# A change to a kernel

A Trainium2 kernel in raw Bass. Each change is traced through the code before it is run; then its result is given, and at the end why.

## The inputs

From the reference program:

~~~python
D_MODEL = 1024
BATCH = 1
SEQ = 256
DEPTH = 1
GRID_W = 64
CTX_LEN = 256
N_MIXERS = 2
N_HEADS = 16
HEAD_DIM = D_MODEL // N_HEADS
NA_MAX_ROWS = 8
NA_COLS = 16
POOL_SIZES = (2, 4, 8, 16)
N_POOL_GROUPS = len(POOL_SIZES)
POOL_GROUP_DIM = D_MODEL // N_POOL_GROUPS
N_EXPERTS = 32
TOP_K = 4
D_EXPERT = D_MODEL
SWIGLU_LIMIT = 7.0
SWIGLU_ALPHA = 1.702
RMS_EPS = 1e-6
N_ATTN_LAYERS = (DEPTH + N_MIXERS - 1) // N_MIXERS
N_POOL_LAYERS = DEPTH // N_MIXERS
kernel_name = 'hybrid_natten_pool_moe_dit'
_drawn_inputs = setup_inputs
def setup_inputs(seed: int = 0) -> dict:
    key = jax.random.key(seed)
    ks = jax.random.split(key, 20)
    f32 = jnp.float32
    D = D_MODEL
    nrm = lambda k, shape, s: jax.random.normal(k, shape, f32) * s
    return {
        'x': nrm(ks[0], (BATCH, SEQ, D), 1.0),
        'c': nrm(ks[1], (BATCH, D), 1.0),
        'ctx': nrm(ks[2], (BATCH, CTX_LEN, D), 1.0),
        'c_ctx': nrm(ks[3], (D,), 1.0),
        'ada_w': nrm(ks[4], (DEPTH, D, 6 * D), 0.5 * D ** -0.5),
        'ada_b': nrm(ks[5], (DEPTH, 6 * D), 0.02),
        'norm_g': 1.0 + nrm(ks[6], (DEPTH, 4, D), 0.05),
        'na_w_qkv': nrm(ks[7], (N_ATTN_LAYERS, D, 3 * D), D ** -0.5),
        'na_w_o': nrm(ks[8], (N_ATTN_LAYERS, D, D), D ** -0.5),
        'na_rpb': nrm(ks[9], (N_ATTN_LAYERS, N_HEADS, 2 * NA_MAX_ROWS - 1, 2 * NA_COLS - 1), 0.1),
        'pool_w': nrm(ks[10], (N_POOL_LAYERS, N_POOL_GROUPS, POOL_GROUP_DIM, POOL_GROUP_DIM), POOL_GROUP_DIM ** -0.5),
        'pool_b': nrm(ks[11], (N_POOL_LAYERS, N_POOL_GROUPS, POOL_GROUP_DIM), 0.02),
        'pool_scale': 1.0 + nrm(ks[12], (N_POOL_LAYERS, D), 0.1),
        'moe_w_router': nrm(ks[13], (DEPTH, D, N_EXPERTS), D ** -0.5),
        'moe_b_router': nrm(ks[14], (DEPTH, N_EXPERTS), 0.01),
        'moe_w_up': nrm(ks[15], (DEPTH, N_EXPERTS, D, 2 * D_EXPERT), D ** -0.5),
        'moe_b_up': nrm(ks[16], (DEPTH, N_EXPERTS, 2 * D_EXPERT), 0.02),
        'moe_w_down': nrm(ks[17], (DEPTH, N_EXPERTS, D_EXPERT, D), D_EXPERT ** -0.5),
        'moe_b_down': nrm(ks[18], (DEPTH, N_EXPERTS, D), 0.02),
    }
def setup_inputs(seed=0):
    import zlib
    import numpy as np
    out = dict(_drawn_inputs(seed))
    spreads = {}
    factors = {'na_rpb': 4.332, 'moe_b_up': 8.0, 'moe_b_down': 8.0, 'moe_b_router': 2.778}
    for name, (base, spread) in spreads.items():
        noise = np.random.default_rng([zlib.crc32(name.encode()), seed]).standard_normal(out[name].shape)
        drawn = base * np.exp(spread * noise) if base else spread * noise
        out[name] = __import__('jax').numpy.asarray(drawn.astype(out[name].dtype))
    for name, factor in factors.items():
        out[name] = (out[name] * factor).astype(out[name].dtype)
    return out
~~~

## The kernel

This version passes the check below. Parts that the changes do not touch are left out, as marked.

~~~python
from contextlib import ExitStack
import concourse.bass as bass
import numpy as np
from concourse import mybir
from concourse.alu_op_type import AluOpType as ALU
F32 = mybir.dt.float32
F32R = mybir.dt.float32r
BF16 = mybir.dt.bfloat16
I32 = mybir.dt.int32
ACT = mybir.ActivationFunctionType
AX = mybir.AxisListType
P = 128
D = 1024
TOK = 256
CTX = 256
KC = D // P
HEADS, HD = 16, 64
GRID_W, ROWS, WIN = 64, 4, 16
RPB_ROWS, RPB_COLS = 15, 31
E, TOPK = 32, 4
SLOTS = 64
TWICE = (6, 14, 22)
HALVES = (2, 4, 9, 11, 17, 19, 26, 28)
HALF_SLOTS = SLOTS // 2
# ... lines 25 to 28 left out
PLACE_OF = [p for p in range(FIXED_PLACES) for _ in range(2 if p in TWICE else 1)] + [FIXED_PLACES]
FIXED = len(PLACE_OF) - 1
NCOL = FIXED + 1 + MAX_EXTRA + 1
EPS = 1e-6
NEG = -1.0e30
NOT_A_LOGIT = -3.0e38
LIMIT, ALPHA = 7.0, 1.702
HALF = 512
RING = 12
ADA0, KK, VV, ADA1, WO = 0, 12, 16, 20, 28
EXP = ADA1 + 4
# ... lines 40 to 43 left out
ADA0_FREED = (2, 4, 7, 10)
Q_BANK = 4
# ... lines 46 to 53 stand in the diff
    with ExitStack() as st:
        def sb(name, shape, dt=F32):
            return st.enter_context(nc.sbuf_tensor(name, shape, dt))
        def also(name, shape):
            with nc.sbuf_tensor(name, shape, F32R) as tensor:
                return tensor
        def sem(name):
            return st.enter_context(nc.semaphore(name))
        pair = [st.enter_context(nc.psum_tensor(f"pair{i}", [P, 2, HALF], F32)) for i in range(4)]
        bank = [pair[i // 2][:, i % 2, :] for i in range(8)]
        ring_low = also("ring_low", [P, RING, 2048])
        ring = sb("ring", [P, RING, 2048])
# ... lines 66 to 73 stand in the diff
        hT = hT_mem[:, :].rearrange("p (k t) -> p k t", k=KC)
        oT = hT_mem[:, 0:2048].rearrange("p (k t) -> p k t", k=KC)
        acc = hT_mem[:, 2048:4096].rearrange("p (t d) -> p t d", t=2)
        kT = kT_mem[:, :].rearrange("p (k t) -> p k t", k=KC)
        x1 = extra[:, 0:2048].rearrange("p (t d) -> p t d", t=2)
        x1T = hT_mem[:, 2048:4096].rearrange("p (k t) -> p k t", k=KC)
        q_mem = sb("q_mem", [P, KC * TOK])
        qT = q_mem[:, :].rearrange("p (k t) -> p k t", k=KC)
# ... lines 82 to 103 left out
        late = sb("late", [P, 4 * D])
# ... lines 105 to 108 left out
        h_high = [m.rearrange("p (k t) -> p k t", k=2) for m in (mod_high[0], mod_high[1], mod_high[2], mod_high[3][:, :])]
        probs = [extra[:, 512 * i:512 * i + 512] for i in range(4)]
        mod_rows = [extra[:, 2048 + HALF * g:2048 + HALF * g + HALF] for g in range(2)]
        gain_high = late_high[:, 3 * D:4 * D]
        adab = sb("adab", [P, 2, HALF])
        gain_rows = adab
# ... lines 115 to 122 stand in the diff
        pick = pT_mem[:, 384:512].rearrange("p (t s) -> p t s", t=2)
        gT = pT_mem[0:E, 768:768 + TOK]
        comb = pT_mem[:, 512:768].rearrange("p (t a s) -> p t a s", t=2, a=2)
        w_high = [pT_high[:, :], gain_high]
        ident = sb("ident", [P, P])
        ones = sb("ones", [P, P])
# ... lines 129 to 136 stand in the diff
        ada_rows = sb("ada_rows", [2 * KC, P])
        scol, hcol = sb("scol", [P, 4, 2, 2]), sb("hcol", [P, 4, 2, 2])
# ... lines 139 to 144 left out
        nmax = sb("nmax", [P, 2, 2])
# ... lines 146 to 157 left out
        rT, count, first = tables[0:E, 0:TOK], tables[0:E, 259:260], tables[0:E, 260:261]
# ... lines 159 to 161 left out
        more = tables[0:E, 280:283]
        owner_fixed, owner_over, base_over, base_fixed = (tables[0:E, a:a + NCOL] for a in (704, 768, 832, 896))
        owner, base, place, inside = (tables[0:E, a:a + NCOL] for a in (320, 384, 448, 512))
# ... lines 165 to 173 left out
        turn = sb("turn", [E, NCOL])
        turn_rank = sb("turn_rank", [E, NCOL])
# ... lines 176 to 181 stand in the diff
        w_split, split_used = sem("w_split"), sem("split_used")
        in_g0, gcol_ready, cols_ready = sem("in_g0"), sem("gcol_ready"), sem("cols_ready")
        rowsT_done, mod_dve, mod_act = sem("rowsT_done"), sem("mod_dve"), sem("mod_act")
        in_c, in_adab, in_x, in_ctx = sem("in_c"), sem("in_adab"), sem("in_x"), sem("in_ctx")
        in_adab_rest = sem("in_adab_rest")
        in_router, in_gain, in_res = sem("in_router"), sem("in_gain"), sem("in_res")
# ... lines 188 to 194 stand in the diff
        adab_zero = sem("adab_zero")
        c_sig, c_silu, c_T, cond_ready = sem("c_sig"), sem("c_silu"), sem("c_T"), sem("cond_ready")
# ... lines 197 to 199 left out
        mod_ready, tr_done, tr_act = sem("mod_ready"), sem("tr_done"), sem("tr_act")
        proj_done, proj_act, proj_dve = sem("proj_done"), sem("proj_act"), sem("proj_dve")
        bias_ready, bias_used = sem("bias_ready"), sem("bias_used")
        s_done, max_ready, exp_ready = sem("s_done"), sem("max_ready"), sem("exp_ready")
        sum_inv, prob_ready, pT_done, pT_ready = sem("sum_inv"), sem("prob_ready"), sem("pT_done"), sem("pT_ready")
        o_done, o_ready = sem("o_done"), sem("o_ready")
# ... lines 206 to 234 left out
        def tiles(b):
            rows = HALF_SLOTS if isinstance(b, int) and b < FIXED and PLACE_OF[b] in HALVES else SLOTS
# ... lines 237 to 245 left out
        def expert_chunk(p, j):
            i = place_in_ring(PER * p + j) % BUFS
            if i == 3:
                return kT_mem[:, :]
            if i == 4:
                return tokens[:, :, :].rearrange("p a d -> p (a d)")
            if i == 8:
                return late[:, :]
            return ring[:, RING_PAIR[i]:RING_PAIR[i] + 2, :].rearrange("p s n -> p (s n)")
        def proj_here(eng, i):
            if i < 2 * KC:
                at, per = i - KC, KC
            else:
                at, per = i - 2 * KC, KC // 2
            if at % per == per - 1:
                eng.wait_ge(split_used, i + 1)
            else:
                eng.wait_ge(proj_done, KC // 2 + i - 8 + 1 - (0 if i < 2 * KC else 1 + at // per))
        def q_bank(b):
            return bank[Q_BANK + b][:, :]
        def step_chunk(s):
            return (QQ[s // 2] if s < KC else KK + (s - KC) // 2)
        def step_columns(s):
# ... lines 269 to 284 stand in the diff
            return k % 2
        def wchunk(n):
            return ring[:, slot_of(n), :]
        def wpair(n, i):
# ... lines 289 to 299 stand in the diff
        LAST_BANKS = ((6, 7), (0, 1))
        carried_rows = pair[3][:, :, :].rearrange("p a n -> p (a n)")
# ... lines 302 to 308 stand in the diff
        def _(sp):
            ada_k = ada_w[0].rearrange("(k p) n -> k p n", p=P)
# ... lines 311 to 313 left out
            def source(n):
# ... lines 315 to 318 left out
                if n < ADA1:
                    half, k4 = (n - VV) // 2, (n - VV) % 2
# ... lines 321 to 326 left out
            def load_modulation(x, i):
                n = ADA0_CHUNKS[x][i]
                rows = ada_w[0].rearrange("(i k p) n -> i p k n", p=P, k=4)[i]
                for kind in range(2):
                    c0 = D * kind + TOK * x
                    sp.dma_start(wpair(n, kind).rearrange("p (k c) -> p k c", k=4), rows[:, :, c0:c0 + TOK]).then_inc(slot_in[n % RING], 16)
            def load(n):
                if n in ADA2:
                    chain = group_of(n - RING)
                    sp.wait_ge(sums_done, sums_past(chain[chain.index(n - RING) + 1]))
                elif n >= RING:
                    sp.wait_ge(ring_free, n - RING + 1)
                src = source(n)
                dst = wchunk(n)
# ... lines 341 to 347 stand in the diff
                load(QQ[x_])
            sp.dma_start(tokens[:, 2:4, :], token_rows(ctx_in)).then_inc(in_ctx, 16)
# ... lines 350 to 373 stand in the diff
                    row = mod[2 * g + j // 2][:, HALF * (j % 2):HALF * (j % 2) + HALF]
                    for q in range(4):
                        sp.dma_start(row[32 * q:32 * q + 32, :], mod_rows[g][32 * j:32 * j + 32, :]).then_inc(in_mod[g], 16)
                for j in range(2):
                    at = 32 * j if g else 64 + 32 * j
                    sp.dma_start(ada_rows[KC * g + 4 * j:KC * g + 4 * j + 4, :],
                                 mod_rows[g][at:at + 1, :].rearrange("a (m p) -> a m p", p=P)).then_inc(in_rows, 16)
            def load_outside(pieces):
                rows = down_4k[0, 1].rearrange("p (k n) -> p k n", k=4)
                for k in pieces:
                    for n in range(1 if k < 3 else 2):
                        c = slice(HALF * n, HALF * n + HALF) if k == 3 else slice(0, D)
                        home = (hT_mem[:, 2048 + D * k:2048 + D * k + D] if k < 2 else bdown_mem if k == 2
# ... lines 387 to 413 stand in the diff
            sp.wait_ge(in_rows, 64)
            load_outside((2,))
            sp.wait_ge(bup_split, 1)
            sp.wait_ge(expert_in[0], 16)
            load_chunk(SECOND, 0, 1)
            for j in range(1, 3):
                sp.wait_ge(ring_free, ADA1 + 2 * j)
                sp.wait_ge(expert_in[j], 16)
# ... lines 422 to 425 left out
            sp.wait_ge(expert_in[3], 16)
# ... lines 427 to 437 left out
            with sp.Fori(FIXED, last_block) as b:
                e = sp.value_load(whose_i[0:1, bass.ds(b, 1)], min_val=0, max_val=E - 1)
                for j in range(PER - 1):
# ... lines 441 to 444 left out
                    for half, landed in enumerate((expert_in[j], last_up_in)):
                        n = slice(2 * D * half, 2 * D * half + 2 * D)
                        rows = up_2k[bass.ds(e, 1), j].rearrange("a p n -> (a p) n")
# ... lines 448 to 460 left out
        def _(pool):
# ... lines 462 to 467 left out
            g.iota(slot_no[:, :, :], [[0, 2], [1, SLOTS]], base=1, channel_multiplier=0,
                   allow_small_or_imprecise_dtypes=True).then_inc(consts, 1)
            pool.wait_ge(pool_step, 2)
            for j in range(4):
                pool.wait_ge(consts, 2 + j)
                g.iota(pmod[32 * j:32 * j + 32, :], [[0, 1]], base=0, channel_multiplier=1,
                       allow_small_or_imprecise_dtypes=True).then_inc(consts, 1)
            pool.wait_ge(consts, 6)
            g.iota(block_no[:, :], [[1, NCOL]], base=0, channel_multiplier=0,
                   allow_small_or_imprecise_dtypes=True).then_inc(consts, 1)
            pool.wait_ge(consts, 7)
            g.affine_select(out=ident[:, :], in_=ident[:, :], compare_op=ALU.not_equal, fill=1.0, base=0,
                            pattern=[[-1, P]], channel_multiplier=1).then_inc(consts, 1)
            g.affine_select(out=before[:, :], in_=ones[:, :], compare_op=ALU.is_gt, fill=0.0, base=0,
                            pattern=[[1, P]], channel_multiplier=-1).then_inc(consts, 1)
# ... lines 483 to 487 left out
            b0 = ada_b[0][0:2 * D].rearrange("(s x j n) -> s j x n", s=2, x=4, j=2)
            for r in range(2):
                for kind in range(2):
                    at = r + 64 * kind
                    pool.dma_start(adab[at:at + 33:32, 0, :].rearrange("j (x n) -> j x n", x=4), b0[kind]).then_inc(in_adab, 16)
# ... lines 493 to 524 stand in the diff
                pool.dma_start(gain_rows[32 * j:32 * j + 32, g_, :],
# ... lines 526 to 541 stand in the diff
            for k in range(2, 6):
# ... lines 543 to 546 left out
        def _(sc):
# ... lines 548 to 557 left out
            sc.wait_ge(in_x, 16)
# ... lines 559 to 562 left out
            s.activation(gcol[:, :], bank[1][:, 2 * KC:4 * KC], ACT.Copy).then_inc(gcol_ready, 1)
            s.activation(condT[:, :, 0:2], bank[1][:, 0:2 * KC].rearrange("p (r k) -> p k r", r=2),
                         ACT.Copy).then_inc(cond_ready, 1)
# ... lines 566 to 576 stand in the diff
                take_tokens(i)
# ... lines 578 to 580 left out
            s.activation(v_mem[:, :], ones[:, 0:1].to_broadcast([P, 4 * D]), ACT.Copy, scale=0.0).then_inc(v_zero, 1)
            sc.wait_ge(v_zero, 1)
            sc.dma_start(v_mem[0:1, :], ada_b[0][2 * D:6 * D].rearrange("(a n) -> a n", a=1)).then_inc(in_adab_rest, 16)
# ... lines 584 to 595 left out
            for b in range(0, KC // 2, 2):
                sc.wait_ge(proj_done, b + 1)
                s.activation(two_rows(b), backwards(q_bank(b)), ACT.Copy, scale=HD ** -0.5).then_inc(proj_act, 1)
            def round_weights(s_):
                chunk_here(sc, step_chunk(s_))
                sc.wait_ge(split_used, s_ - 1)
                slot, cols = step_columns(s_)
                s.activation(w_high[s_ % 2], ring[:, slot, cols], ACT.Copy).then_inc(w_rounded, 1)
            def take_projections(first):
                for i in range(first, first + (8 if first < 16 else 4), 2):
                    proj_here(sc, i)
                    if i < 16:
                        s.activation(kT[:, i - 8, :], bank[i % 8][:, :], ACT.Copy).then_inc(proj_act, 1)
                    else:
# ... lines 610 to 628 stand in the diff
            for s_ in range(2 * KC + 1, 2 * KC + 5):
                round_weights(s_)
            sc.wait_ge(sums_done, sums_past(32))
            take_projections(16)
            for s_ in range(2 * KC + 5, 3 * KC):
                round_weights(s_)
            for m in range(EARLY):
# ... lines 636 to 726 left out
        def _(ve):
            d = nc.vector
            steps = [0]
            def step(ins):
                ins.then_inc(dve_step, 1)
                steps[0] += 1
                ve.wait_ge(dve_step, steps[0])
# ... lines 734 to 775 left out
            def sum_rows(i):
                n = SUMS[i]
                chain = group_of(n)
                k = chain.index(n)
                chunk_here(ve, n)
                if k == 0:
                    ve.wait_ge(in_adab_rest, 16)
                    at = 0 if n == ADA1 else 2 * D
                    so_far = v_mem[:, at:at + 2 * D]
                else:
                    ve.wait_ge(sums_done, sums_past(chain[k - 1]))
                    so_far = wchunk(chain[k - 1])
                d.scalar_tensor_tensor(wchunk(n), wchunk(n), condT[:, k, 0:1], so_far, ALU.mult, ALU.add).then_inc(sums_done, 1)
            def add_rows(x_):
# ... lines 790 to 792 left out
                d.tensor_tensor(adab[:, 0, n], bank[x_ % 2][:, n], adab[:, 0, n], ALU.add).then_inc(rows_ready, 1)
            def take_columns(x_):
# ... lines 795 to 800 left out
                for part in range(2):
                    d.scalar_tensor_tensor(scol[:, x_, :, part], cols[:, 2:4, part], 1.0, gains, ALU.add, ALU.mult).then_inc(cols_ready, 1)
                    d.tensor_copy(hcol[:, x_, :, part], cols[:, 0:2, part]).then_inc(cols_ready, 1)
# ... lines 804 to 822 stand in the diff
                if s >= 2:
                    ve.wait_ge(split_used, s - 1)
                slot, cols = step_columns(s)
                w = ring[:, slot, cols]
                if s < KC + 2:
                    step(d.tensor_copy(w_high[s % 2], w))
                else:
                    ve.wait_ge(w_rounded, s - KC - 1)
                d.tensor_tensor(ring_low[:, slot, cols], w, w_high[s % 2], ALU.subtract).then_inc(w_split, 1)
# ... lines 832 to 872 left out
            split_weights(7)
# ... lines 874 to 876 left out
            split_weights(8)
# ... lines 878 to 904 stand in the diff
                    ins = d.scalar_tensor_tensor(mod_rows[1], bank[7][:, :], one_more[:, 0:1], gain_rows[:, 1, :],
                                                 ALU.add, ALU.mult)
                ins.then_inc(mod_rows_ready, 1)
            def scores(m):
                p, t = m // 2, m % 2
# ... lines 910 to 921 stand in the diff
                    ve.wait_ge(prob_ready, 2 * m - 2)
# ... lines 923 to 942 stand in the diff
                    make_mod_rows(BC_AT.index(m - 1))
            invert(DUOS - 1)
            take_o(HEADS // 2 - 2)
            take_o(HEADS // 2 - 1)
            def scale_router():
# ... lines 948 to 950 left out
                d.tensor_tensor(wr2, wr[:, :, :], scale2_col.unsqueeze(2).to_broadcast([P, KC, E]), ALU.mult).then_inc(wr_ready, 1)
                step(d.tensor_tensor(wr_shift, wr[:, :, :], shift2_col.unsqueeze(2).to_broadcast([P, KC, E]), ALU.mult))
                d.tensor_scalar(ident4, slot_no[:, 0, 0:E], pmod[:, 0:1], 1.0, ALU.subtract, ALU.is_equal)
                d.tensor_reduce(wr_sum, wr_shift.rearrange("p k e -> p e k"), AX.X, ALU.add).then_inc(wr_ready, 1)
# ... lines 955 to 1141 left out
        def _(pe):
# ... lines 1143 to 1188 left out
            def parts_of(s):
                k = s % KC
                pe.wait_ge(w_split, s + 1)
                if s < KC:
                    pe.wait_ge(x_split, k // 2 + 1)
                elif s < 2 * KC:
                    pe.wait_ge(ctx_split, k // 2 + 1)
                slot, cols = step_columns(s)
                w_parts = ring_low[:, slot, cols], w_high[s % 2], w_high[s % 2]
                h_parts = h_high[k // 2][:, k % 2, :], h_high[k // 2][:, k % 2, :], hT_low[:, k, :]
                return list(enumerate(zip(w_parts, h_parts)))
            def query_step(k, tiles=range(KC)):
                parts = parts_of(k)
                if k == 0:
                    pe.wait_ge(tr_act, 4)
                    for b in range(KC // 2):
# ... lines 1205 to 1212 stand in the diff
                        last.then_inc(split_used, 1)
                    if k == KC - 1 and i % 2 == 1:
                        mm(q_bank(i // 2), zeros[:, 0:P], zeros[:, P:P + HALF], start=False, stop=True).then_inc(proj_done, 1)
# ... lines 1216 to 1250 left out
            def value_step(s):
                half, k2 = (s - 2 * KC) // 4, (s - 2 * KC) % 4
# ... lines 1253 to 1255 left out
                for k in (2 * k2, 2 * k2 + 1):
                    c = slice(HALF * (k % 2), HALF * (k % 2) + HALF)
                    for t in range(4):
# ... lines 1259 to 1267 left out
                        if t == 3 and k % 2 == 1:
                            last.then_inc(split_used, 1)
                        elif k == KC - 1:
                            last.then_inc(proj_done, 1)
            def score(m):
                p, t = m // 2, m % 2
                if m >= 2:
# ... lines 1275 to 1302 stand in the diff
            pe.wait_ge(proj_dve, 8)
            for m in range(EARLY):
# ... lines 1305 to 1307 left out
            for m in range(DUOS):
# ... lines 1309 to 1315 left out
                if m == BC_AT[0]:
                    pe.wait_ge(sums_done, sums_past(ADA1 + KC - 1))
                    sum_partitions(ADA1 + KC - 1)
# ... lines 1319 to 1322 left out
                if m >= 2:
                    mix(m - 2)
# ... lines 1325 to 1331 stand in the diff
                    for k in range(KC):
                        if t == 0 and i == 0 and k % 2 == 0:
# ... lines 1334 to 1336 left out
                        last = mm(bank[4 + 2 * t + i][:, :], oT[:, k, P * t:P * t + P],
                                  wpair(WO, k)[:, HALF * i:HALF * i + HALF], start=k == 0, stop=k == KC - 1)
# ... lines 1339 to 1450 left out
            def block_step(b, p, is_first=False, is_again=False, is_last=True):
                parts, rows, cols = tiles(b)
# ... lines 1453 to 1468 left out
                def add_bias(half):
                    for n in range(parts):
                        ins = mm(up_out(half, n), bsel[:, 0:rows], up_columns(bup_parts, half, n),
                                 start=not is_first, stop=False)
                        if (half, n) == (0, 0) and not (is_first or is_again):
                            ins.then_inc(ring_free, 1)
                def chunk_arrived(j):
# ... lines 1476 to 1487 stand in the diff
                if not is_first:
# ... lines 1489 to 1567 left out
            def is_fixed(b):
                return isinstance(b, int)
# ... lines 1570 to 1597 left out
~~~

## The check

Each version is built for the chip and then run in the instruction-level simulator with its race detector on. The run must end, and the outputs must be finite and agree with the reference within bounds. A version can fail by a data race, a semaphore race, a deadlock, NaN or inf, wrong values, a read of memory that it has not written, or a refusal by the build. The simulator fills memory that was never written with NaN and refuses most reads of bytes that still belong to an earlier tile.

## Change 1, to the kernel above

~~~diff
--- before.py
+++ after.py
@@ -46,8 +46,13 @@
 PER, UPS = 6, 4
 BUFS = 9
 OUTSIDE = PER - 1
+IN_HALVES = ((1, 4), (2, 3))
 RING_PAIR = {0: 6, 1: 8, 2: 4, 5: 10, 6: 0, 7: 2}
-BIAS_SLOTS, BIAS_ROWS = 10, 6
+COL_TILE, KEY_COLS = GRID_W // 2, GRID_W // 2 + WIN // 2
+BIAS_SLOTS, BIAS_KEYS = 12, KEY_COLS * ROWS
+SIDE = (KEY_COLS - COL_TILE) * ROWS
+KEYS = BIAS_KEYS + CTX
+BIAS_SPAN = (ROWS - 1) * RPB_COLS + KEY_COLS + WIN // 2
 SUMS_AT = 5
 def build(nc, x, c, ctx_in, c_ctx, ada_w, ada_b, norm_g, w_qkv, w_o, rpb, w_router, b_router,
           w_up, b_up, w_down, b_down, out):
@@ -66,8 +71,8 @@
         kT_mem = sb("kT_mem", [P, KC * 512])
         tokens = sb("tokens", [P, 4, D])
         extra = sb("extra", [P, 3 * D])
-        bias = tokens[:, :, :].rearrange("p a d -> p (a d)")[:, 0:BIAS_SLOTS * BIAS_ROWS * GRID_W].rearrange(
-            "p (b c) -> p b c", c=BIAS_ROWS * GRID_W)
+        bias = tokens[:, :, :].rearrange("p a d -> p (a d)")[:, 0:BIAS_SLOTS * 2 * BIAS_KEYS].rearrange(
+            "p (b t c) -> p b t c", t=2, c=BIAS_KEYS)
         hT_low_mem = also("hT_low", [P, KC * 512])
         hT_low = hT_low_mem[:, :].rearrange("p (k t) -> p k t", k=KC)
         hT_mem = sb("hT_mem", [P, KC * 512])
@@ -115,8 +120,8 @@
         one_more = sb("one_more", [P, 1])
         pT_high = also("pT_high", [P, 1024])
         pT_mem = sb("pT_mem", [P, 1024])
-        probsT = hT_mem[:, 2048:4096].rearrange("p (u k t) -> p u k t", u=4, k=4)
-        wtmp = extra[:, 0:2 * GRID_W].rearrange("p (i c) -> p i c", i=2)
+        probsT = hT_mem[:, 2048:4096].rearrange("p (u n) -> p u n", u=4)
+        wtmp = extra[:, 0:2 * KEY_COLS].rearrange("p (i c) -> p i c", i=2)
         grow = pT_mem[0:2 * KC, 640:768]
         crow, csig = pT_mem[0:2 * KC, 768:896], pT_mem[0:2 * KC, 896:1024]
         small = pT_mem[:, 0:12 * E].rearrange("p (i e) -> p i e", e=E)
@@ -129,8 +134,8 @@
         before = sb("before", [P, P])
         pmod = sb("pmod", [P, 1])
         slot_no = sb("slot_no", [P, 2, SLOTS])
-        qcol = sb("qcol", [P, 1])
-        wmask = sb("wmask", [P, GRID_W])
+        key_limits = sb("key_limits", [P, 2, 2])
+        wmask = sb("wmask", [P, 2, KEY_COLS])
         neghalf = sb("neghalf", [P, 1])
         condT = sb("condT", [P, KC, 32])
         gcol = sb("gcol", [P, 2 * KC])
@@ -176,6 +181,7 @@
         middle, last_one, number = sb("middle", [E, 1]), sb("last_one", [E, 1]), sb("number", [E, 1])
         slot_in = [sem(f"slot_in{i}") for i in range(RING)]
         expert_in = [sem(f"expert_in{j}") for j in range(PER)]
+        half_free, half_in = sem("half_free"), [sem(f"half_in{i}") for i in range(len(IN_HALVES))]
         last_in, last_up_in, outside_in = sem("last_in"), sem("last_up_in"), sem("outside_in")
         ring_free = sem("ring_free")
         split_step, x_split, ctx_high, ctx_split = sem("split_step"), sem("x_split"), sem("ctx_high"), sem("ctx_split")
@@ -188,7 +194,7 @@
         gain_ones, mod_rows_ready = sem("gain_ones"), sem("mod_rows_ready")
         in_mod = [sem(f"in_mod{g}") for g in range(2)]
         in_bdown, in_bup, out_done = sem("in_bdown"), sem("in_bup"), sem("out_done")
-        in_bias = [sem(f"in_bias{i}") for i in range(BIAS_SLOTS)]
+        in_bias = [sem(f"in_bias{i}") for i in range(BIAS_SLOTS // 2)]
         pool_step = sem("pool_step")
         consts = sem("consts")
         dve_step = sem("dve_step")
@@ -269,16 +275,24 @@
             return slot_of(step_chunk(s)), slice(D * (s % 2), D * (s % 2) + D)
         def token_rows(src):
             return src[0].rearrange("(t p) d -> p t d", p=P)
-        def by_row(t):
-            return t.rearrange("p (r c) -> p r c", c=GRID_W)
+        def by_tile(t):
+            return t.rearrange("p (a n) -> p a n", n=P)
         def backwards(t):
-            return by_row(t)[:, :, ::-1]
+            return by_tile(t)[:, :, ::-1]
+        def own(part, t):
+            if len(t.shape) == 2 and part == 1:
+                return t[:, P:P + CTX]
+            if part == 1:
+                return t[:, :, P:P + CTX]
+            if len(t.shape) == 2:
+                return t.rearrange("p (a n) -> p a n", n=P)[:, 0:4:3, :]
+            return t.rearrange("p k (a n) -> p k a n", n=P)[:, :, 0:4:3, :]
         def sums_past(n):
             return SUMS.index(n) + 1
         def group_of(n):
             return (tuple(range(ADA1, ADA1 + KC)), ADA2)[0 if n < ADA1 + KC else 1]
         def two_rows(b):
-            return by_row(q_mem[:, HALF * b:HALF * b + HALF])
+            return by_tile(q_mem[:, HALF * b:HALF * b + HALF])
         def ada_row(k):
             return k // 2
         def ada_group(k):
@@ -289,11 +303,24 @@
             return ring[:, slot_of(n + i // 2), D * (i % 2):D * (i % 2) + D]
         def load_bias(eng, h):
             s = h % BIAS_SLOTS
-            for half in range(2):
-                first = (h * RPB_ROWS + 5 - half) * RPB_COLS + 15 - (GRID_W - 1)
-                src = bass.AP(rpb.tensor, first, [[1, GRID_W], [RPB_COLS, BIAS_ROWS], [1, GRID_W]])
-                dst = bias[64 * half:64 * half + 64, s, :]
-                eng.dma_start(dst.rearrange("p (i c) -> p i c", i=BIAS_ROWS), src).then_inc(in_bias[s], 16)
+            first = (h * RPB_ROWS + 4) * RPB_COLS + RPB_COLS // 2 - (COL_TILE - 1) - WIN // 2
+            src = bass.AP(rpb.tensor, first, [[1, COL_TILE], [RPB_COLS, ROWS], [1, BIAS_SPAN]])
+            eng.dma_start(bias_span(h), src).then_inc(in_bias[s // 2], 16)
+        def bias_span(h):
+            if h < BIAS_SLOTS:
+                return extra[:, 2 * P + BIAS_SPAN * h:2 * P + BIAS_SPAN * h + BIAS_SPAN]
+            return late[:, 2 * D + BIAS_SPAN * (h - BIAS_SLOTS):2 * D + BIAS_SPAN * (h - BIAS_SLOTS) + BIAS_SPAN]
+        def overlapped(span):
+            return bass.AP(span.tensor, span.offset + WIN // 2,
+                           [span.ap[0], [-(WIN // 2), 2], [1, KEY_COLS], [RPB_COLS, ROWS]])
+        def first_key(t):
+            return (P - SIDE) * t
+        def main_key(t):
+            return (KEYS - P) * t
+        def side_key(t):
+            return (KEYS - SIDE) * (1 - t)
+        def side_rows(t):
+            return slice((P - SIDE) * t, (P - SIDE) * t + SIDE)
         def number_of_blocks(eng):
             eng.wait_ge(tables_ready, 1)
             return eng.value_load(total_i[0:1, 0:1], min_val=FIXED + 1, max_val=FIXED + 1 + MAX_EXTRA)
@@ -302,7 +329,7 @@
         TR_BANK = [4, 5, 6, 7, 0, 1, 0, 1]
         DUOS = HEADS
         EARLY = 2
-        MASK_AT = [5 + i for i in range(HEADS - BIAS_SLOTS)]
+        MASK_AT = [3 + i for i in range(HEADS - BIAS_SLOTS)]
         BC_AT = [1, 5]
         block = st.enter_context(nc.Block())
         @block.sync
@@ -341,7 +368,7 @@
                 if len(src.shape) == 3:
                     dst = dst.rearrange("p (k n) -> p k n", k=src.shape[1])
                 sp.dma_start(dst, src).then_inc(slot_in[n % RING], 16)
-            sp.dma_start(tokens[:, 0:2, :], token_rows(x)).then_inc(in_x, 16)
+            sp.dma_start(tokens[:, 0:2, :], x[0].rearrange("(r a c) d -> c r a d", r=ROWS, a=2)).then_inc(in_x, 16)
             for x_ in range(3):
                 load_modulation(x_, 0)
                 load_modulation(x_, 1)
@@ -350,24 +377,32 @@
             load_modulation(3, 0)
             load_modulation(3, 1)
             load(QQ[3])
-            for n in range(KK, ADA1 + 4):
+            for n in (12, 13, 14, 20, 15, 21, 16, 22, 23, 17, 32, 33, 18, 24, 34, 25):
                 load(n)
             sp.wait_ge(tr_done, 8)
-            for i, n in enumerate((32, 33, 24, 34, 25, 35, 44, 26, 36, 27, 37, 28, 38, 29, 30, 31)):
+            for i, n in enumerate((35, 19, 26, 44, 36, 27, 37, 28)):
                 load(n)
-                if i < BIAS_SLOTS:
-                    load_bias(sp, i)
+                load_bias(sp, i)
+            for i in range(8, BIAS_SLOTS):
+                load_bias(sp, i)
+            load(38)
             up_2k = w_up[0].rearrange("e (j p k) n -> e j p (k n)", p=P, k=2)
             down_4k = w_down[0].rearrange("e (j p k) n -> e j p (k n)", p=P, k=4)
-            def load_chunk(e, j, p):
+            def load_chunk(e, j, p, n=slice(0, 4 * D), landed=None):
                 src = (up_2k[bass.ds(e, 1), j] if j < UPS else down_4k[bass.ds(e, 1), j - UPS])
-                sp.dma_start(expert_chunk(p, j), src.rearrange("a p n -> (a p) n")).then_inc(expert_in[j], 16)
+                sp.dma_start(expert_chunk(p, j)[:, n], src.rearrange("a p n -> (a p) n")[:, n]).then_inc(
+                    expert_in[j] if landed is None else landed, 16)
             def load_expert(e, p, chunks=range(PER)):
                 for j in chunks:
                     q = PER * p + j
+                    n = slice(0, 4 * D)
+                    sp.wait_ge(expert_in[j], 16 * p - (16 if j == OUTSIDE else 0))
+                    if (p, j) in IN_HALVES:
+                        sp.wait_ge(half_free, IN_HALVES.index((p, j)) + 1)
+                        load_chunk(e, j, p, slice(0, 2 * D), half_in[IN_HALVES.index((p, j))])
+                        n = slice(2 * D, 4 * D)
                     sp.wait_ge(ring_free, EXP + q - BUFS + (0 if q <= OUTSIDE + BUFS else 1))
-                    sp.wait_ge(expert_in[j], 16 * p - (16 if j == OUTSIDE else 0))
-                    load_chunk(e, j, p)
+                    load_chunk(e, j, p, n)
             def spread(g):
                 sp.wait_ge(mod_rows_ready, g + 1)
                 for j in range(4):
@@ -387,27 +422,27 @@
                                 else outside_columns(k, n))
                         sp.dma_start(home, rows[:, k, c]).then_inc(outside_in, 16)
             def rest_of_bias(h):
-                sp.wait_ge(bias_used, 2 * ((h - BIAS_SLOTS) // 2 + 1))
+                sp.wait_ge(split_used, 3 * KC)
                 load_bias(sp, h)
             sp.wait_ge(sums_done, sums_past(36))
             load_chunk(0, 0, 0)
-            rest_of_bias(10)
-            rest_of_bias(11)
+            load(29)
             sp.wait_ge(sums_done, sums_past(38))
             load_chunk(0, 1, 0)
-            rest_of_bias(12)
-            rest_of_bias(13)
+            load(30)
             sp.wait_ge(sums_done, sums_past(44))
             sp.dma_start(bup, b_up[0]).then_inc(in_bup, 16)
-            rest_of_bias(14)
-            rest_of_bias(15)
+            load(31)
+            for h in range(BIAS_SLOTS, HEADS):
+                rest_of_bias(h)
             spread(0)
             sp.wait_ge(bc_done, 2)
             load_chunk(0, 2, 0)
+            sp.wait_ge(bias_ready, HEADS)
             spread(1)
             sp.wait_ge(s_done, DUOS)
             load_chunk(0, 3, 0)
-            sp.wait_ge(bias_used, DUOS)
+            sp.wait_ge(bias_used, 2 * DUOS)
             load_chunk(0, 4, 0)
             for g in range(2):
                 sp.wait_ge(in_mod[g], 256)
@@ -493,32 +528,32 @@
             powers(0, 2)
             pool.wait_ge(consts, 9)
             pool.wait_ge(rstd_ready, 1)
-            for j in range(2):
-                pool.wait_ge(pool_step, 2 + j)
-                g.iota(qcol[64 * j:64 * j + 64, :], [[0, 1]], base=GRID_W - 1, channel_multiplier=-1,
+            for t in range(2):
+                g.iota(key_limits[:, t, 0:1], [[0, 1]], base=P * t + P - 1 - WIN // 2 * ROWS - 3, channel_multiplier=-1,
                        allow_small_or_imprecise_dtypes=True).then_inc(pool_step, 1)
-            pool.wait_ge(pool_step, 4)
-            g.iota(wmask[:, :], [[1, GRID_W]], base=0, channel_multiplier=0,
+                g.iota(key_limits[:, t, 1:2], [[0, 1]], base=P * t + P - 1 + (WIN // 2 - 1) * ROWS, channel_multiplier=-1,
+                       allow_small_or_imprecise_dtypes=True).then_inc(pool_step, 1)
+            g.iota(wmask[:, :, :], [[ROWS * (COL_TILE - WIN // 2), 2], [ROWS, KEY_COLS]], base=0, channel_multiplier=0,
                    allow_small_or_imprecise_dtypes=True).then_inc(pool_step, 1)
-            pool.wait_ge(pool_step, 5)
-            g.tensor_scalar(qcol[:, :], qcol[:, :], -float(WIN // 2), 0.0, ALU.add, ALU.max).then_inc(pool_step, 1)
-            pool.wait_ge(pool_step, 6)
-            g.tensor_scalar(qcol[:, :], qcol[:, :], float(GRID_W - WIN), 0.0, ALU.min, ALU.add).then_inc(pool_step, 1)
             pool.wait_ge(pool_step, 7)
-            g.tensor_scalar(wmask[:, :], wmask[:, :], qcol[:, 0:1], None, ALU.subtract).then_inc(pool_step, 1)
-            pool.wait_ge(pool_step, 8)
-            g.tensor_scalar(wtmp[:, 0, :], wmask[:, :], 0.0, NEG, ALU.is_lt, ALU.mult).then_inc(pool_step, 1)
-            g.tensor_scalar(wtmp[:, 1, :], wmask[:, :], float(WIN - 1), NEG, ALU.is_gt, ALU.mult).then_inc(pool_step, 1)
-            pool.wait_ge(pool_step, 10)
-            g.tensor_tensor(wmask[:, :], wtmp[:, 0, :], wtmp[:, 1, :], ALU.add).then_inc(pool_step, 1)
-            pool.wait_ge(pool_step, 11)
+            g.tensor_scalar(key_limits[:, :, 0], key_limits[:, :, 0], float(ROWS * (GRID_W - WIN)), 0.0, ALU.min,
+                            ALU.add).then_inc(pool_step, 1)
+            g.tensor_scalar(key_limits[:, :, 1], key_limits[:, :, 1], float(ROWS * (WIN - 1)), 0.0, ALU.max,
+                            ALU.add).then_inc(pool_step, 1)
+            for t in range(2):
+                pool.wait_ge(pool_step, 9 + 3 * t)
+                g.tensor_scalar(wtmp[:, 0, :], wmask[:, t, :], key_limits[:, t, 0:1], NEG, ALU.is_lt, ALU.mult).then_inc(pool_step, 1)
+                g.tensor_scalar(wtmp[:, 1, :], wmask[:, t, :], key_limits[:, t, 1:2], NEG, ALU.is_gt, ALU.mult).then_inc(pool_step, 1)
+                pool.wait_ge(pool_step, 11 + 3 * t)
+                g.tensor_tensor(wmask[:, t, :], wtmp[:, 0, :], wtmp[:, 1, :], ALU.add).then_inc(pool_step, 1)
+            pool.wait_ge(pool_step, 15)
             powers(1, 2)
             pool.dma_start(wr[:, :, :], w_router[0].rearrange("(k p) e -> p k e", p=P)).then_inc(in_router, 16)
             pool.dma_start(br[:, :], b_router[0:1, :].to_broadcast([P, E])).then_inc(in_router, 16)
             for j in range(4):
                 pool.wait_ge(ctx_high, j + 1)
-                g.tensor_tensor(hT_low[:, 2 * j:2 * j + 2, TOK:2 * TOK], hT[:, 2 * j:2 * j + 2, TOK:2 * TOK],
-                                h_high[j][:, :, TOK:2 * TOK], ALU.subtract).then_inc(ctx_split, 1)
+                g.tensor_tensor(own(1, hT_low[:, 2 * j:2 * j + 2, :]), own(1, hT[:, 2 * j:2 * j + 2, :]),
+                                own(1, h_high[j]), ALU.subtract).then_inc(ctx_split, 1)
             pool.wait_ge(rowsT_done, 4)
             for g_, j, i in ((0, 0, 1), (0, 1, 1), (1, 0, 2), (1, 1, 2), (1, 2, 3), (1, 3, 3)):
                 h = slice(HALF * (j % 2), HALF * (j % 2) + HALF)
@@ -526,16 +561,19 @@
                                norm_g[0][i:i + 1, h].to_broadcast([32, HALF])).then_inc(in_gain, 16)
             def mask_bias(h):
                 s = h % BIAS_SLOTS
-                pool.wait_ge(in_bias[s], 32 * (h // BIAS_SLOTS + 1))
-                rows8 = bias[:, s, :].rearrange("p (i c) -> p i c", c=GRID_W)
-                g.tensor_tensor(rows8, rows8, wmask[:, :].unsqueeze(1).to_broadcast([P, BIAS_ROWS, GRID_W]),
+                pool.wait_ge(in_bias[s // 2], 32 * (h // BIAS_SLOTS + 1))
+                if h >= BIAS_SLOTS:
+                    pool.wait_ge(bias_used, 4 * ((h - BIAS_SLOTS) // 2 + 1))
+                keys = bias[:, s, :, :].rearrange("p t (c r) -> p t c r", r=ROWS)
+                g.tensor_tensor(keys, overlapped(bias_span(h)), wmask[:, :, :].unsqueeze(3).to_broadcast([P, 2, KEY_COLS, ROWS]),
                                 ALU.add).then_inc(bias_ready, 1)
+            pool.wait_ge(tr_done, 8)
             for h in range(BIAS_SLOTS):
                 mask_bias(h)
             for m in range(DUOS):
                 pool.wait_ge(sum_inv, m + 1)
                 for j in range(2):
-                    pr = probs[2 * (m % 2) + j]
+                    pr = probs[2 * (m % 2) + j][:, 0:KEYS]
                     g.tensor_scalar(pr, pr, rinv[:, m % 2, j:j + 1], 1.0, ALU.mult, ALU.mult).then_inc(prob_ready, 1)
                 if m in MASK_AT:
                     mask_bias(BIAS_SLOTS + MASK_AT.index(m))
@@ -566,11 +604,12 @@
             def take_tokens(i):
                 sc.wait_ge(tr_done, i + 1)
                 t, k0 = i // 2, 4 * (i % 2)
-                s.activation(hT[:, k0:k0 + 4, P * t:P * t + P], bank[TR_BANK[i]][:, :].rearrange("p (k t) -> p k t", k=4),
+                at = P * (0, 3, 1, 2)[t]
+                s.activation(hT[:, k0:k0 + 4, at:at + P], bank[TR_BANK[i]][:, :].rearrange("p (k t) -> p k t", k=4),
                              ACT.Copy).then_inc(tr_act, 1)
             def modulate_odd(part, chunks):
                 for k in chunks:
-                    h = hT[:, k, TOK * part:TOK * part + TOK]
+                    h = own(part, hT[:, k, :])
                     s.activation(h, h, ACT.Identity, bias=hcol[:, ada_row(k), ada_group(k), part:part + 1],
                                  scale=scol[:, ada_row(k), ada_group(k), part:part + 1]).then_inc(mod_act, 1)
             for i in range(4):
@@ -610,19 +649,20 @@
                         h = slice(HALF * ((i - 16) // 4), HALF * ((i - 16) // 4) + HALF)
                         s.activation(v[:, i % 4, h], bank[i % 8][:, :], ACT.Copy).then_inc(proj_act, 1)
             def softmax_exp(m):
+                if m == 0:
+                    sc.wait_ge(bias_ready, BIAS_SLOTS)
                 sc.wait_ge(max_ready, m + 1)
                 if m >= 2:
                     sc.wait_ge(pT_done, m - 1)
                 for j in range(2):
-                    s.activation(probs[2 * (m % 2) + j], pair[m % 2][:, j, :], ACT.Exp, bias=nmax[:, m % 2, j:j + 1],
+                    s.activation(probs[2 * (m % 2) + j][:, 0:KEYS], pair[m % 2][:, j, 0:KEYS], ACT.Exp, bias=nmax[:, m % 2, j:j + 1],
                                  accum_out=psum_p[:, m % 2, j:j + 1]).then_inc(exp_ready, 1)
             def take_probsT(m):
                 sc.wait_ge(pT_done, m + 1)
                 if m >= 2:
                     sc.wait_ge(o_done, m - 1)
                 a = 2 * (m % 2)
-                s.activation(probsT[:, a:a + 2, :, :].rearrange("p u k t -> p (u k t)"),
-                             pair[2][:, :, :].rearrange("p u c -> p (u c)"), ACT.Copy).then_inc(pT_ready, 1)
+                s.activation(probsT[:, a:a + 2, 0:KEYS], pair[2][:, :, 0:KEYS], ACT.Copy).then_inc(pT_ready, 1)
             for s_ in range(KC + 2, 2 * KC + 1):
                 round_weights(s_)
             take_projections(8)
@@ -804,19 +844,19 @@
                 ve.wait_ge(cols_ready, 4 * x_ + 4)
             def modulate_even(part, chunks):
                 for k in chunks:
-                    h = hT[:, k, TOK * part:TOK * part + TOK]
+                    h = own(part, hT[:, k, :])
                     d.tensor_scalar(h, h, scol[:, ada_row(k), ada_group(k), part:part + 1],
                                     hcol[:, ada_row(k), ada_group(k), part:part + 1], ALU.mult, ALU.add).then_inc(mod_dve, 1)
             def split_x(j):
                 ve.wait_ge(mod_dve, j + 1)
                 ve.wait_ge(mod_act, j + 1)
-                h = hT[:, 2 * j:2 * j + 2, 0:TOK]
-                step(d.tensor_copy(h_high[j][:, :, 0:TOK], h))
-                d.tensor_tensor(hT_low[:, 2 * j:2 * j + 2, 0:TOK], h, h_high[j][:, :, 0:TOK], ALU.subtract).then_inc(x_split, 1)
+                h = own(0, hT[:, 2 * j:2 * j + 2, :])
+                step(d.tensor_copy(own(0, h_high[j]), h))
+                d.tensor_tensor(own(0, hT_low[:, 2 * j:2 * j + 2, :]), h, own(0, h_high[j]), ALU.subtract).then_inc(x_split, 1)
             def high_ctx(j):
                 ve.wait_ge(mod_dve, 4 + j + 1)
                 ve.wait_ge(mod_act, 4 + j + 1)
-                d.tensor_copy(h_high[j][:, :, TOK:2 * TOK], hT[:, 2 * j:2 * j + 2, TOK:2 * TOK]).then_inc(ctx_high, 1)
+                d.tensor_copy(own(1, h_high[j]), own(1, hT[:, 2 * j:2 * j + 2, :])).then_inc(ctx_high, 1)
             def split_weights(s):
                 if s % 2 == 0:
                     chunk_here(ve, step_chunk(s))
@@ -878,27 +918,28 @@
             for j in range(1, 4):
                 high_ctx(j)
             take_queries()
-            for k in range(1, KC):
-                split_weights(8 + k)
-                sum_rows(k - 1)
-            split_weights(16)
-            sum_rows(KC - 1)
+            split_weights(9)
+            for s_, sums in enumerate(((0,), (1,), (2, 3), (4,), (5,), (6,), (7,)), KC + 2):
+                split_weights(s_)
+                for i in sums:
+                    sum_rows(i)
             take_projections(8)
-            for k in range(1, 4):
-                split_weights(16 + k)
-                sum_rows(KC + k - 1)
-            split_weights(20)
-            sum_rows(KC + 3)
-            split_weights(21)
+            for s_, sums in enumerate(((8, 9), (10,), (11,), (12,), ()), 2 * KC + 1):
+                split_weights(s_)
+                for i in sums:
+                    sum_rows(i)
             take_projections(16)
-            sum_rows(KC + 4)
+            sum_rows(13)
             split_weights(22)
+            sum_rows(14)
             split_weights(23)
+            sum_rows(15)
             def make_mod_rows(g):
                 if g == 0:
                     ve.wait_ge(in_gain, 96)
                     ve.wait_ge(gain_ones, 1)
                 ve.wait_ge(bc_done, g + 1)
+                ve.wait_ge(bias_ready, BIAS_SLOTS)
                 if g == 0:
                     ins = d.tensor_tensor(mod_rows[0], bank[7][:, :], gain_rows[:, 0, :], ALU.mult)
                 else:
@@ -910,12 +951,14 @@
                 ve.wait_ge(s_done, m + 1)
                 if t == 0:
                     ve.wait_ge(bias_ready, 2 * p + 2)
-                sl, b0 = pair[m % 2][:, :, 0:256], 2 * p % BIAS_SLOTS
-                d.tensor_tensor(sl, sl, bias[:, b0:b0 + 2, 2 * GRID_W * (1 - t):2 * GRID_W * (1 - t) + 256], ALU.add).then_inc(bias_used, 1)
-                ve.wait_ge(bias_used, m + 1)
+                b0 = 2 * p % BIAS_SLOTS
+                for at, key, n in ((SIDE * t, main_key(t), P), (P * (1 - t), side_key(t), SIDE)):
+                    sl = pair[m % 2][:, :, key:key + n]
+                    d.tensor_tensor(sl, sl, bias[:, b0:b0 + 2, t, at:at + n], ALU.add).then_inc(bias_used, 1)
+                ve.wait_ge(bias_used, 2 * m + 2)
                 if m >= 2:
                     ve.wait_ge(exp_ready, 2 * m - 2)
-                d.tensor_reduce(nmax[:, m % 2, :], pair[m % 2][:, :, :], AX.X, ALU.max, negate=True).then_inc(max_ready, 1)
+                d.tensor_reduce(nmax[:, m % 2, :], pair[m % 2][:, :, 0:KEYS], AX.X, ALU.max, negate=True).then_inc(max_ready, 1)
             def invert(m):
                 ve.wait_ge(exp_ready, 2 * m + 2)
                 if m >= 2:
@@ -923,20 +966,19 @@
                 d.reciprocal(rinv[:, m % 2, :], psum_p[:, m % 2, :]).then_inc(sum_inv, 1)
             def take_o(p):
                 ve.wait_ge(o_done, 2 * p + 2)
-                d.tensor_copy(by_row(oT[:, p, :]), backwards(bank[6][:, 0:TOK])).then_inc(o_ready, 1)
-            scores(0)
-            sum_rows(KC + 5)
-            scores(1)
-            invert(0)
-            sum_rows(KC + 6)
-            invert(1)
+                for a in range(2):
+                    heads = bank[6][:, P * a:P * a + P][:, ::-1].rearrange("p (c r) -> p r c", r=ROWS)
+                    rows = oT[:, p, :].rearrange("p (r a c) -> p a r c", r=ROWS, a=2)[:, a, :, :]
+                    d.tensor_copy(rows, heads).then_inc(o_ready, 1)
+            for m in range(EARLY):
+                scores(m)
+            for m in range(EARLY):
+                invert(m)
             take_projections(20)
             for m in range(EARLY, DUOS):
                 scores(m)
                 if m > EARLY:
                     invert(m - 1)
-                if m == EARLY:
-                    sum_rows(KC + 7)
                 if m >= 5 and m % 2 == 1:
                     take_o((m - 5) // 2)
                 if m - 1 in BC_AT:
@@ -1205,8 +1247,8 @@
                         mm(q_bank(b), zeros[:, 0:P], zeros[:, P:P + HALF], start=True, stop=False)
                 for i in tiles:
                     for part, (w, h) in parts:
-                        last = mm(q_bank(i // 2)[:, TOK * (i % 2):TOK * (i % 2) + TOK], w[:, P * i:P * i + P], h[:, 0:TOK],
-                                  start=False, stop=False)
+                        last = mm(by_tile(q_bank(i // 2)[:, TOK * (i % 2):TOK * (i % 2) + TOK]), w[:, P * i:P * i + P],
+                                  own(0, h), start=False, stop=False)
                         if part == 0 and i == KC - 1 and k % 2 == 1:
                             last.then_inc(ring_free, 1)
                     if i == KC - 1:
@@ -1275,28 +1317,41 @@
                     pe.wait_ge(exp_ready, 2 * m - 2)
                 for j in range(2):
                     p0 = HD * j
-                    last = mm(pair[m % 2][:, j, :], qT[p0:p0 + HD, p, P * t:P * t + P], kT[p0:p0 + HD, p, :],
-                              start=True, stop=True)
+                    last = mm(pair[m % 2][:, j, 0:KEYS], qT[p0:p0 + HD, p, P * t:P * t + P],
+                              kT[p0:p0 + HD, p, first_key(t):first_key(t) + KEYS], start=True, stop=True)
                 last.then_inc(s_done, 1)
             def transpose_probs(m):
                 pe.wait_ge(prob_ready, 2 * m + 2)
                 if m >= 1:
                     pe.wait_ge(pT_ready, m)
+                t = m % 2
                 for j in range(2):
-                    for kc in range(4):
-                        last = tr(pair[2][:, j, P * kc:P * kc + P], probs[2 * (m % 2) + j][:, P * kc:P * kc + P], ident[:, :])
+                    weights, side = probs[2 * (m % 2) + j], side_rows(t)
+                    for kc in range(3):
+                        key = SIDE * t + P * kc
+                        tr(pair[2][:, j, P * kc:P * kc + P], weights[:, key:key + P], ident[:, :])
+                    turn = mm if t else tr
+                    last = turn(pair[2][side, j, KEYS - SIDE:KEYS], weights[side, side_key(t):side_key(t) + SIDE], ident[side, side])
                 last.then_inc(pT_done, 1)
             def mix(m):
                 p, t = m // 2, m % 2
                 pe.wait_ge(pT_ready, m + 1)
                 if t == 0 and p >= 1:
-                    pe.wait_ge(o_ready, p)
-                for kc in range(4):
+                    pe.wait_ge(o_ready, 2 * p)
+                def key_tile(kc):
                     for j in range(2):
                         h = 2 * p + j
-                        last = mm(bank[6][HD * j:HD * j + HD, P * t:P * t + P], v[:, kc, HD * h:HD * h + HD],
-                                  probsT[:, 2 * (m % 2) + j, kc, :], start=kc == 0, stop=kc == 3)
-                last.then_inc(o_done, 1)
+                        last = mm(bank[6][HD * j:HD * j + HD, P * t:P * t + P], v[:, kc + t, HD * h:HD * h + HD],
+                                  probsT[:, 2 * (m % 2) + j, P * kc:P * kc + P], start=kc == 0, stop=kc == 2)
+                    return last
+                key_tile(0)
+                side = side_rows(t)
+                for j in range(2):
+                    h = 2 * p + j
+                    mm(bank[6][HD * j:HD * j + HD, P * t + side.start:P * t + side.stop], v[side, 3 * (1 - t), HD * h:HD * h + HD],
+                       probsT[side, 2 * (m % 2) + j, KEYS - SIDE:KEYS], start=False, stop=False)
+                key_tile(1)
+                key_tile(2).then_inc(o_done, 1)
             for s in range(2 * KC, 2 * KC + 6):
                 value_step(s)
             pe.wait_ge(proj_act, 8)
@@ -1325,7 +1380,7 @@
             transpose_probs(DUOS - 1)
             mix(DUOS - 2)
             mix(DUOS - 1)
-            pe.wait_ge(o_ready, HEADS // 2)
+            pe.wait_ge(o_ready, HEADS)
             pe.wait_ge(mod_rows_ready, 2)
             for t in range(2):
                 for i in range(2):
@@ -1476,12 +1531,16 @@
                     if is_first and j == OUTSIDE:
                         pe.wait_ge(outside_in, 5 * 16)
                     elif not is_again:
+                        if (p, j) in IN_HALVES:
+                            pe.wait_ge(half_in[IN_HALVES.index((p, j))], 16)
                         expert_chunk_here(pe, place_no, j)
                 def up_chunk(j):
                     chunk_arrived(j)
                     for k in (2 * j, 2 * j + 1):
                         up(0, k)
                         last = up(1, k)
+                        if k == 0 and is_fixed(b) and b < len(IN_HALVES):
+                            last.then_inc(half_free, 1)
                     if is_last:
                         last.then_inc(ring_free, 1)
                 place_no = p if is_fixed(b) else b + (FIXED_PLACES - FIXED)
~~~

### Trace

1. Hunks in order.
   - Constants: `BIAS_SLOTS` 12, `KEY_COLS` 40, `BIAS_KEYS` 160, `SIDE` 32, `KEYS` 416, `BIAS_SPAN` 141.
   - `bias` becomes [P,12,2,160] in `tokens`. `probsT`, `wtmp` and `wmask` are reshaped, and `key_limits` replaces `qcol`.
   - Semaphores `half_free` and `half_in` are new; `in_bias` shrinks to 6.
   - Helpers: `by_tile`, `own`, `load_bias`, `bias_span`, `overlapped` and the key helpers. `MASK_AT` starts at 3.
   - SP: x loads column-major, the loads are reordered, experts load in halves, and the waits of `rest_of_bias` change.
   - Pool: new mask arithmetic and `mask_bias`.
   - ACT and DVE: token placement, `own` slices, `KEYS` widths, sums schedule, `scores`, `take_o`.
   - PE: query output, `score`, `transpose_probs`, `mix`, the final `o_ready`, and the half chunks.

2. Space. `bias` needs 12*2*160 = 3840 of 4096 columns. Spans in `extra` run from 256 to 256+12*141 = 1948, below `mod_rows` at 2048 and above `wtmp`, which ends at 80. Spans 12..15 take `late` 2048..2612, below `gain_high` at 3072. These fit.

3. Is the rpb source in bounds? `first` is 465h+100. For h=15 the last element is 7075+31+93+140 = 7339, below 7440. Within a span, 8+39+93 = 140, the last column. Closed.

4. Does the bias match its query? x lands at partition 4c+r and `backwards` reverses each tile, so a query sits at partition 4(31-c)+(3-r). The source then gives rpb row 4+(3-r)+kr = 7-r+kr. The column is k-c+15 for tile 0 (offset 8) and k-8-c+15 for tile 1 (offset 0, keys from column 24). Both are right.

5. Mask limits. The lower limit is 4(cq-8)+r-3, clamped to at most 192; the upper is 4(cq+7)+r, at least 60. The mask compares 4k. Lower: k <= cq-9 is masked for every r. Upper: k >= cq+8 is masked. `pool_step` goes 2, then 6, 7, 9, 11, 12, 14, 15, matching the waits 7, 9, 11, 12, 14, 15. The base 2 agrees with the old count. The body of `powers` is left out.

6. Key layout. `take_tokens` puts x tiles at 0 and 384 and ctx at 128 and 256. For t=0 keys are 0..415 and the side block is local 384..415. For t=1 they are 96..511, with side at local 0..31 and main at 288..415. The `scores` pairs are (0,0,128),(128,384,32) and (32,288,128),(0,0,32), which agree.

7. Do side queries match? For t=0, partitions 0..31 are columns 24..31, and no lower column reaches column 32 or more; `v[0:32, 3]` is tile 1's start. For t=1, partitions 96..127 are columns 32..39, and `v[96:128, 0]` holds columns 24..31. The three full tiles read `v[:, kc + t]`. The side matmul has `start=False` after `key_tile(0)` opened the same columns, so it adds. `take_probsT` copies stale columns 384..415 on the other partitions, but banks 4 and 5 held projections and no matmul reads those copies. The defaults of `mm` are left out.

8. Counts. `take_o` increments `o_ready` twice; `mix` waits 2p and the end waits 16. `scores` adds 2 per duo; the waits are 2m+2, 4 and 8 for refills, and 32 before tokens become an expert chunk. `mask_bias(12)` at m=3 waits 4, which duos 0 and 1 supply. These agree.

9. Does ACT overwrite unread spans with `probs`? `softmax_exp(0)` waits `bias_ready` 12 first. Masks write `tokens` only after `tr_done` 8. Closed.

10. Expert halves. (1,4) reuses the place of (0,0) and (2,3) that of (1,0). `half_free` rises after both `up(.,0)` of blocks 0 and 1, and the second half still waits `ring_free`. Each `half_in` is used once.

11. Load order. 44 waits for the sum of 33, while 27 is queued behind it. The order of `SUMS` is left out; the old list also put 44 before 27, and the new one only moves 26 ahead of it. No cycle is shown. `load(31)` waits `ring_free` 20, which PE supplies from V work.

12. `in_bias`. Heads 0 and 1 each add 16 to `in_bias[0]`. Heads 12 and 13 map to s=0 and s=1, so they also add 16 each to `in_bias[0]`. Pool waits `32 * (h // BIAS_SLOTS + 1)`: 32 for heads 0 and 1, 64 for 12 and 13. Can head 12's increment arrive before Pool has passed the wait for 32? The old `rest_of_bias` waited on `bias_used`, which DVE raises after `bias_ready`, hence after Pool's wait. The new one reads `sp.wait_ge(split_used, 3 * KC)`, and the `bias_used` wait has moved to Pool's side of the refill.

13. Does `split_used` 24 imply Pool's wait in another way? It comes from PE's last value step. That needs `w_split` 24 from `split_weights(23)`, which DVE issues before `scores(0)`, the first DVE wait on `bias_ready` in this part. `round_weights(23)` on ACT precedes `softmax_exp(0)`. Pool's `ctx_split` precedes its masks. The PE lines around the last value steps are partly left out, but those steps use banks 4..7, which must be finished before `transpose_probs(0)`; the printed part of `score` waits on exponents only for m >= 2.

14. Other SP waits before head 12 include `sums_done` for 36, 38 and 44, plus `ring_free` up to 20. The sums wait on `in_adab_rest`, weights and earlier sums, none on bias. No SP wait names `in_bias`. Nothing orders loads 0 and 1, or Pool's wait for 32, before load 12. The Trainium skill's DMA page says completion is not FIFO per issuing engine, and that transfers in flight on one semaphore can fill each other's count. So 16 from head 0 and 16 from head 12 can meet 32 while head 1 is outstanding. Heads 14 and 15 repeat this on `in_bias[1]`. By contrast, `load_expert` places `sp.wait_ge(expert_in[j], 16 * p ...)` before reusing a semaphore.

15. Weighing. Geometry, masks, spans and counts hold. Unseen parts are the `SUMS` order, `powers` and some PE lines. The fault that the printed lines support is the reuse of `in_bias[0]` and `in_bias[1]` with no ordering against Pool's first waits. It is an ordering fault whatever the timing, so the forecast is a report of a semaphore race.

Verdict before the run: it fails with a semaphore race (chance of passing: 35 in 100).

### Result

The version failed with a data race.

~~~text
PsumBankConflict: PSUM bank conflict (core 0): PE WRITE(pair3) and the earlier PE WRITE(pair3) both use PSUM bank 6, partitions 0-31, and nothing orders them: the earlier instruction is PE instruction #803 and engine PE is only synchronized with PE instructions through #798. PSUM collision: two Tensor Engine matmuls from different row tiles (stationary operands at SBUF partitions 0 and 96, tiling mode 32x64) write the same PSUM bank quadrant (partitions 0-63 and 0-63) without ordering. The PE array runs different row tiles of one tiling mode concurrently; on trn2 this is NRT error 1004 (PSUM_COLLISION) at 4 or more fp32 columns per matmul and silently wrong sums at 1-2 columns.
Prior Instruction I-4055 :  PE Matmult out=[dt.float32@pair3_set:[[1024, 64], [1, 32]]] in=[dt.float32@hT_mem_set+2432:[[4096, 32], [1, 32]], dt.float32@v_mem_set+3072:[[4096, 32], [1, 64]]] start_tensor_calc=False stop_tensor_calc=False tile_size=(32, 64) tile_position=(0, 0) 
Current Instruction I-4077 :  PE Matmult out=[dt.float32@pair3_set+224:[[1024, 64], [1, 32]]] in=[dt.float32@hT_mem_set+396672:[[4096, 32], [1, 32]], dt.float32@v_mem_set+393216:[[4096, 32], [1, 64]]] start_tensor_calc=False stop_tensor_calc=False tile_size=(32, 64) tile_position=(96, 0) 
~~~

## Trying a fix

The message names two writes of `pair3`, bank 6, partitions 0-63. The earlier, #803, reads `v_mem` at 3072 (`v[0:32, 3]`, head 0) and writes columns 0-31: the side matmul of `mix(0)`. The current one reads offset 393216 (partition 96) and writes columns 224-255: that of `mix(1)`. Their row tiles are 0 and 96, in 32x64 mode. The change's `side_rows(t)` matmuls set this off. For `t == 1`, `mix` waits only on `pT_ready`, likely for transposes issued before `mix(0)`; known progress stops at #798. Disjoint columns do not help, since the collision goes by bank quadrant. A repair must complete `mix(m - 1)` before the odd side matmuls. `o_done` at `m` says so. Even `mix` calls already wait on `o_ready`; side transposes write different quadrants.

~~~diff
--- before.py
+++ after.py
@@ -1346,4 +1346,6 @@
                     return last
                 key_tile(0)
+                if t == 1:
+                    pe.wait_ge(o_done, m)
                 side = side_rows(t)
                 for j in range(2):
~~~

Each `mix` raises `o_done` once, on its last matmul, so count `m` covers both side matmuls of `mix(m - 1)`; the next increment follows this wait on PE, so it adds neither a deadlock nor a semaphore race. The shared `in_bias` looks safe: load 38 follows the first bias loads on SP, and its sum precedes head 12, provided its increments are ordered behind theirs on each engine. Later expert halves remain unproved by this run. Passing is likely. Chance of passing: 77 in 100.

The patched version passed the check.

The run confirms that the wait removes the reported conflict; it does not show the patched version on a chip, where it was not run. The patch cures the fault: `o_done` at `m` makes the whole of `mix(m - 1)` complete before the odd side matmuls. `key_tile(0)` still comes before the wait. The try's "A repair must complete `mix(m - 1)`" was too strict: by the rule it is enough that the side matmuls of that call are complete, or that the two sets write different banks. No other printed place needs this mend.

## Why change 1 failed

The rule, in the message and on the Trainium skill's PSUM page, is that different row tiles of one tiling mode may not write one bank × quadrant at the same time, and that software has to order them. Before the change, `mix` issued only full-height matmuls over `probsT`, so its writes into `bank[6]` never came from two row tiles, and queue order was enough. Full-height `key_tile` matmuls also stand between the two side matmuls; whether they would keep them apart on a chip is not shown.

The trace in hindsight. Step 7 missed the fault. It checked values, and rightly: "The side matmul has `start=False` after `key_tile(0)` opened the same columns, so it adds." It did not list row tiles, and so took PE's queue order as enough for writes into one bank.

Even duos were already covered: `mix(2)` waits for `o_ready` 2, which follows `o_done` 2.

Steps 14 and 15 took the reuse of `in_bias` for the fault, and so forecast a semaphore race. Those lines are unchanged in the patched version, which met no semaphore race. Step 14's "Nothing orders loads 0 and 1" before load 12 was too wide: `load(38)` is issued on SP after the first twelve bias loads, and SP waits for `sums_past(38)` before head 12. A semaphore increment is a strongly ordered write, so where load 38 uses the same DMA engines as those bias loads, its full count follows their increments. An increment ordered after the ones that a wait counted is safe. The source lines of load 38 are left out, so its spread over the engines is likely rather than shown.

To carry over. Where a kernel issues partial-height matmuls, list each one's stationary start partition and output bank × quadrant; two different row tiles of one tiling mode may not write the same one at the same time, so they need separate banks or quadrants, a completion wait, direct or through another engine, or an explicit drain, even from one PE queue and into disjoint columns.
